# A change to a kernel

A Trainium2 kernel in Tile. Each change is traced through the code before it is run; then its result is given, and at the end why.

## The inputs

From the reference program:

~~~python
D_MODEL = 1024
BATCH = 1
SEQ = 1024
DEPTH = 2
CHUNK = 64
Q_BLOCK = 128
A_HEADS = 8
A_HEAD_DIM = 64
A_WIDTH = A_HEADS * A_HEAD_DIM
IDX_HEADS = 8
IDX_DIM = 64
TOPK_MAX = 256
B_WIDTH = 512
B_GROUPS = 8
SHORT_CONV = 3
C_WIDTH = 512
POOL_WINDOWS = (2, 4, 8, 16)
C_GROUPS = len(POOL_WINDOWS)
C_GROUP_DIM = C_WIDTH // C_GROUPS
D_HEADS = 8
D_NOPE = 64
D_ROPE = 32
D_V = 64
Q_LORA = 384
KV_LORA = 256
ROPE_BASE = 10000.0
D_FF = 2816
FFN_CONV = 3
LN_EPS = 1e-5
RMS_EPS = 1e-6
DN_ALPHA = (2 * DEPTH) ** 0.25
DN_BETA = (8 * DEPTH) ** -0.25
NEG = -1e30
EVEN_SIZES = (A_WIDTH, A_WIDTH, A_WIDTH, IDX_HEADS * IDX_DIM, IDX_DIM, IDX_HEADS,
              B_WIDTH, B_WIDTH, B_WIDTH)
EVEN_IN = sum(EVEN_SIZES)
EVEN_OUT = A_WIDTH + B_WIDTH
ODD_SIZES = (C_WIDTH, Q_LORA, KV_LORA, D_ROPE)
ODD_IN = sum(ODD_SIZES)
ODD_OUT = C_WIDTH + D_HEADS * D_V
N_EVEN = (DEPTH + 1) // 2
N_ODD = DEPTH // 2
kernel_name = "hybrid_streaming_dsa_shortconv_pool_mla"
~~~

The reference program's inputs, by name, type and shape:

~~~text
x: float32 [1, 1024, 1024]
c: float32 [1, 1024]
ada_w: float32 [2, 1024, 6144]
ada_b: float32 [2, 6144]
ln_mix_g: float32 [2, 1024]
ln_mix_b: float32 [2, 1024]
ln_ffn_g: float32 [2, 1024]
ln_ffn_b: float32 [2, 1024]
ev_w_in: float32 [1, 1024, 3656]
ev_conv_w: float32 [1, 3, 512]
ev_w_out: float32 [1, 1024, 1024]
od_w_in: float32 [1, 1024, 1184]
pool_w: float32 [1, 4, 128, 128]
pool_scale: float32 [1, 512]
q_norm_g: float32 [1, 384]
w_uq: float32 [1, 384, 768]
kv_norm_g: float32 [1, 256]
w_ukv: float32 [1, 256, 1024]
od_w_out: float32 [1, 1024, 1024]
ffn_w_up: float32 [2, 1024, 5632]
ffn_conv_w: float32 [2, 3, 5632]
ffn_w_down: float32 [2, 2816, 1024]
~~~

## The kernel

This version passes the check below. Parts that the changes do not touch are left out, as marked.

~~~python
import numpy as np
from contextlib import ExitStack
from copy import copy
from itertools import chain
import concourse.bass as bass
import concourse.tile as tile
from concourse import mybir
from concourse._compat import with_exitstack
F32 = mybir.dt.float32
F32R = mybir.dt.float32r
I32 = mybir.dt.int32
BF16 = mybir.dt.bfloat16
# ... lines 13 to 16 left out
P = 128
D = 1024
S = 1024
KD = D // P
HALF = 512
DEPTH = 2
D_FF = 2816
NPAIR = D_FF // P
GRP = NPAIR // 2
ALPHA = (2 * DEPTH) ** 0.25
LN_EPS = 1e-5
RMS_EPS = 1e-6
TOPK = 256
BIG = 1e30
LOWEST = -3e38
NEGMASK = -float(2 ** 100)
NH = 8
# ... lines 34 to 42 stand in the diff
    w = np.asarray(w)
    k = w.shape[0] // P
    return np.ascontiguousarray(
        w[:, cols].reshape(k, P, -1).transpose(1, 0, 2).reshape(P, -1)
    )
def _chan(v):
    v = np.asarray(v)
    return np.ascontiguousarray(v.reshape(-1, P).T)
def layout(inp):
    a = {}
    inp = {k: np.asarray(v) for k, v in inp.items()}
    a["xT"] = np.ascontiguousarray(inp["x"][0].T).reshape(KD, P, S)
    a["cT"] = _chan(inp["c"][0])
    a["ada_w"] = np.ascontiguousarray(
        inp["ada_w"].reshape(DEPTH, D, 6, KD, P).transpose(0, 2, 3, 4, 1)
    )
    a["c_row"] = np.ascontiguousarray(np.broadcast_to(inp["c"], (P, D)))
    a["ada_0"] = np.ascontiguousarray(
        inp["ada_w"][0, :, : 2 * D].reshape(KD, P, 2, KD, P).transpose(3, 1, 0, 2, 4)
    ).reshape(KD, P, KD, 2 * P)
    a["ada_b"] = _chan(inp["ada_b"])
    a["ln"] = np.concatenate(
        [_chan(inp[n]) for n in ("ln_mix_g", "ln_mix_b", "ln_ffn_g", "ln_ffn_b")], axis=1
    )
    r = np.arange
    w = inp["ev_w_in"][0]
# ... lines 69 to 75 left out
    a["w_ev"] = np.stack([_tiles(w, r(s, s + 128)) for s in starts])
    a["ev_conv"] = np.ascontiguousarray(
        inp["ev_conv_w"][0].reshape(3, 4, P).transpose(2, 1, 0)
    )
    a["w_evo"] = np.stack(
        [_tiles(inp["ev_w_out"][0], r(128 * i, 128 * i + 128)) for i in range(KD)]
    )
    w = inp["od_w_in"][0]
    a["w_od"] = np.stack([_tiles(w, r(128 * i, 128 * i + 128)) for i in range(9)])
    sw = np.concatenate([r(16, 32), r(0, 16)])
    a["w_kr"] = _tiles(w, np.concatenate([1152 + r(32), 1152 + sw]))
    a["pool_w"] = np.ascontiguousarray(inp["pool_w"][0])
    a["pool_s"] = _chan(inp["pool_scale"][0])
    a["lat_g"] = np.concatenate(
        [_chan(inp["q_norm_g"][0]), _chan(inp["kv_norm_g"][0])], axis=1
    )
    a["w_uq"] = np.stack(
        [
            _tiles(inp["w_uq"][0], np.concatenate([96 * h + r(96), 96 * h + 64 + sw]))
# ... lines 95 to 97 left out
    a["w_uk"] = np.stack(
        [
            _tiles(
                inp["w_ukv"][0],
                np.concatenate([256 * p + r(64), 256 * p + 128 + r(64)]),
# ... lines 103 to 106 left out
    a["w_uv"] = _tiles(
        inp["w_ukv"][0], np.concatenate([128 * h + 64 + r(64) for h in range(NH)])
    )
    a["w_odo"] = np.stack(
        [_tiles(inp["od_w_out"][0], r(128 * i, 128 * i + 128)) for i in range(KD)]
    )
    a["w_up"] = np.stack(
        [
            np.stack(
                [_tiles(inp["ffn_w_up"][l], r(128 * i, 128 * i + 128)) for i in range(2 * NPAIR)]
            )
            for l in range(DEPTH)
        ]
    )
    a["ffn_conv"] = np.stack(
        [
            np.ascontiguousarray(
                inp["ffn_conv_w"][l].reshape(3, 2 * NPAIR, P).transpose(2, 1, 0)
            )
            for l in range(DEPTH)
        ]
    )
    def pairs(w, k, d):
        k = np.concatenate([r(P * i, P * i + P) for i in k])
        return [
# ... lines 132 to 160 stand in the diff
    dist = -np.abs(p_ + 896 - j_).astype(f)
    dist = np.where((p_ < 64) & (j_ >= 960), f(-BIG), dist)
    a["c_dist"] = dist.astype(f)
    a["c_id"] = np.eye(P, dtype=f)
    blk = np.arange(2, 8)[None, :]
    limit = blk * 128 + 64 + 64 * (p_ >= 64)
    a["c_lim"] = np.concatenate([limit - (TOPK - 1), TOPK - (limit - (TOPK - 1))], axis=1).astype(f)
    a["c_bits"] = np.ascontiguousarray(
        np.broadcast_to(
            np.repeat((1 << np.arange(31)).astype(np.int32), 6)[None, :], (P, 31 * 6)
        )
    )
    slopes = np.array([2.0 ** (-(i + 1)) for i in range(NH)])
    a["c_qs"] = np.ascontiguousarray(
        np.repeat((64 ** -0.5 / slopes).reshape(4, 2), 64, axis=1).T.astype(f)
# ... lines 176 to 178 left out
    cs = np.concatenate([np.cos(ang), np.cos(ang), -np.sin(ang), np.sin(ang)], axis=0)
    a["c_rope"] = np.ascontiguousarray(
        np.concatenate([cs, 96 ** -0.5 * cs], axis=0).astype(f)
# ... lines 182 to 192 left out
def trunk(ctx, tc, t, out):
    nc = tc.nc
    V, A, G, T = nc.vector, nc.scalar, nc.gpsimd, nc.tensor
    def pool(name, bufs=1, side="left", space=None):
        if space is not None:
# ... lines 198 to 208 left out
    def defer(delay, fn):
        later.append((clock[0] + delay, len(later), fn))
        later.sort(key=lambda e: e[0])
    def tick():
        while later and later[0][0] <= clock[0]:
            later.pop(0)[2]()
    def drain():
        while later:
            later.pop(0)[2]()
    def load(dst, src, eng=None):
        (eng or nc.sync).dma_start(dst, src)
    def const(name, shape, dt=F32, src=None):
        c = cpool.tile(shape, dt, name=name)
        load(c, t[src or name])
# ... lines 223 to 230 left out
    def half(hf):
        return slice(hf * HALF, (hf + 1) * HALF)
    def split(hi, lo, src, lo_eng="dve"):
        A.copy(hi, src)
        (V if lo_eng == "dve" else G).tensor_tensor(lo, src, hi.bitcast(F32), ALU.subtract)
    def fetch(src, name):
        raw = wpool.tile([P, 1024], F32, tag="raw", name=f"raw_{name}", bufs=2)
        load(raw[:, : src.shape[-1]], src)
        return raw
    def divide(raw, n, name, lo_eng="dve"):
        hi = wpool.tile([P, 1024], F32R, tag="whi", name=f"whi_{name}")
        lo = wpool.tile([P, 1024], F32R, tag="wlo", name=f"wlo_{name}")
        split(hi[:, :n], lo[:, :n], raw[:, :n], lo_eng=lo_eng)
        return hi[:, :n], lo[:, :n]
    def weights(src, name, lo_eng="dve"):
        raw = fetch(src, name)
        with tc.high_priority(offset=AHEAD):
            return divide(raw, src.shape[-1], name, lo_eng)
    def mm3(ps, w, x, start, stop, more=False):
        (wh, wl), (xh, xl) = w, x
        T.matmul(ps, lhsT=wh, rhs=xh, start=start, stop=False, skip_group_check=more)
        T.matmul(ps, lhsT=wh, rhs=xl, start=False, stop=False, skip_group_check=more)
        T.matmul(ps, lhsT=wl, rhs=xh, start=False, stop=stop, skip_group_check=more)
        spend(3 * max(ps.shape[-1], 60) / 2400.0)
    def project(ps, w, m, xs):
        n = len(xs)
        for k in range(n):
            o = slice(k * m, (k + 1) * m)
            mm3(ps, (w[0][:, o], w[1][:, o]), xs[k], k == 0, k == n - 1)
        tick()
    ident = const("ident", [P, P], src="c_id")
    ones = wpool.tile([P, 1024], F32, tag="raw", name="ones", bufs=2)[:, :2]
# ... lines 263 to 265 left out
    cT = wpool.tile([P, 1024], F32, tag="raw", name="cT", bufs=2)[:, :KD]
    load(cT, t["cT"])
    ln = const("ln", [P, 8 * DEPTH * 4])
    cond = cpool.tile([P, KD], F32, name="cond")
    A.activation(cond, cT, AF.Silu)
# ... lines 271 to 274 left out
    mod = [cpool.tile([P, 6, KD], F32, name=f"mod{l}") for l in range(DEPTH)]
    def columns(hi, lo, n):
        ps = bank("cs")
        for j in range(n):
            for x in (hi, lo):
                T.matmul(
# ... lines 281 to 283 left out
                    start=x is hi,
                    stop=x is lo,
# ... lines 286 to 288 left out
    def bias_of(l, p):
        b = p.tile([P, 6, KD], F32, name=f"ada_b{l}", bufs=1)
        load(b, t["ada_b"][:, l * 48 : l * 48 + 48].rearrange("p (a b) -> p a b", b=KD))
# ... lines 292 to 297 left out
    class Modulation:
        def __init__(self, tp, bp, l, parts, n, bufs):
# ... lines 300 to 302 left out
            self.cond = tp.tile([P, D], F32, tag="cond", name=f"cond_row{l}", bufs=1)
            load(self.cond, t["c_row"])
            A.activation(self.cond, self.cond, AF.Silu)
            self.done = 0
        def step(self):
# ... lines 308 to 313 left out
            for e in range(D // n):
                o = slice(e * n, (e + 1) * n)
                raw = self.tp.tile([P, n], F32, tag="mod_raw", name="mod_raw", bufs=self.bufs)
# ... lines 317 to 332 left out
        f = cpool.tile([P, 4, KD], F32, tag="affine", name=name, bufs=2)
# ... lines 334 to 340 left out
    class Stream:
# ... lines 342 to 357 left out
        def row(self, tag, name, dt=F32):
            if tag == "mod_raw":
                return [self.rows.tile([P, HALF], dt, tag=tag, name=name, bufs=2) for _ in "01"]
            w = S + 2 if tag[0] == "u" else S
            x = self.rows.tile([P, w], dt, tag=tag, name=name, bufs=1 if tag == "cond" else 2)
            return [x[:, half(e)] for e in range(2)]
# ... lines 364 to 368 left out
        def xs(self, hf):
# ... lines 370 to 375 left out
    SQUARES = [(f"sq{e}", "ln_sq", 1) for e in range(2)] + [
        (tag, "ln_sq") for tag in ("sq", "sq", "xo", "xo", "h32", "h32")
    ]
    class Norm:
        def __init__(self, st, hf, gate, first=False, r=None):
# ... lines 381 to 390 left out
        def tile(self, tag, name, bufs=None):
            n = self.c.stop - self.c.start
            return self.st.tmp.tile([P, HALF], F32, tag=tag, name=name, bufs=bufs)[:, :n]
        def residual(self, dt, ps):
            xa = self.st.tmp.tile([P, HALF], F32, tag="xa", name="xa")
            if self.first:
                load(xa, t["xT"][dt, :, half(self.hf)])
                G.tensor_scalar(xa, xa, ALPHA, 0.0, ALU.mult, ALU.add)
            else:
                load(xa, xa_dram[self.hf, dt])
            self.r[dt] = self.st.r.tile([P, HALF], F32, tag="r", name="r")
            self.gated(dt, ps, xa)
        def more(self, dt, ps):
            self.gated(dt, ps, self.r[dt])
# ... lines 405 to 409 left out
        def add(self, n, order=range(KD)):
# ... lines 411 to 417 left out
        def mean(self):
# ... lines 419 to 422 left out
            if self.end:
                self.sq = []
                for dt in range(KD):
                    V.tensor_tensor(r[dt], r[dt], mean, ALU.subtract)
                    self.sq.append(self.tile(*SQUARES[dt]))
# ... lines 428 to 473 left out
    class Early:
# ... lines 475 to 479 left out
        def fetch(self):
            if not self.steps:
                return
            hf, dt = self.steps.pop(0)
            raw = self.pool.tile([P, 1024], F32, tag="raw", name=f"raw_{self.wsrc}_e", bufs=2)
            load(raw[:, :HALF], t[self.wsrc][dt][:, self.k0 * P : (self.k0 + 4) * P])
            load(raw[:, HALF:], t["xT"][dt, :, half(hf)] if self.first else xa_dram[hf, dt])
            self.loaded.append((hf, dt, raw))
        def prepare(self):
            if not self.loaded:
                return
            hf, dt, raw = self.loaded.pop(0)
            hi = wpool.tile([P, 1024], F32R, tag="whi", name=f"whi_{self.wsrc}_e")
            lo = wpool.tile([P, 1024], F32R, tag="wlo", name=f"wlo_{self.wsrc}_e")
            split(hi[:, :HALF], lo[:, :HALF], raw[:, :HALF])
            if self.first:
                G.tensor_scalar(raw[:, HALF:], raw[:, HALF:], ALPHA, 0.0, ALU.mult, ALU.add)
            self.ready.append((hf, dt, raw, hi, lo))
        def product(self):
            if self.ready:
                hf, dt, raw, hi, lo = self.ready[0]
                self.ps = bank("early")
                project(self.ps, (hi, lo), P, self.xs)
        def store(self):
            if self.ready:
                hf, dt, raw, hi, lo = self.ready.pop(0)
                xa, ps = raw[:, HALF:], self.ps
                V.scalar_tensor_tensor(xa, ps, self.gate[:, dt : dt + 1], xa, ALU.mult, ALU.add)
                load(xa_dram[hf, dt], xa)
        def stages(self):
            self.fetch()
            yield
            yield
            while self.loaded or self.ready:
                if self.loaded[0][1] == 0:
                    self.xs = []
                    yield from self.ysplit(self.loaded[0][0], self.xs)
                self.prepare()
                self.fetch()
                yield
                yield
                self.product()
# ... lines 522 to 524 left out
    def out_proj(st, wsrc, k0, ysplit, gate, f, first):
        for hf in range(2):
            ks = range(8) if hf else range(k0, k0 + 4)
            xs = ysplit(hf, ks)
            nm = Norm(st, hf, gate, first and hf)
            for dt in range(KD):
                src = t[wsrc][dt][:, ks[0] * P : (ks[-1] + 1) * P]
                w = weights(src, f"{wsrc}_{hf}_{dt}", lo_eng="pool" if hf else "dve")
                ps = bank("oproj")
                project(ps, w, P, xs)
                nm.residual(dt, ps)
# ... lines 536 to 538 left out
    class Ffn:
        def __init__(self, l, st, gate, f, dst, between):
# ... lines 541 to 543 left out
            with ExitStack() as s:
                self.bp = s.enter_context(pool(f"blk{l}", bufs=12))
                self.taps = self.bp.tile([P, 2 * NPAIR, 3], F32, name=f"taps{l}", bufs=1)
                load(self.taps, t["ffn_conv"][l])
                self.t2, self.t3, self.t4 = ([self.block(e) for _ in range(4)] for e in "234")
                self.cv = s.enter_context(pool(f"cv{l}", bufs=2))
# ... lines 550 to 552 left out
                with ExitStack() as f:
                    self.fx = f.enter_context(pool(f"fx{l}", bufs=2, space=PSUM))
                    with ExitStack() as u:
                        self.tmp = u.enter_context(pool(f"up{l}"))
                        self.strassen()
                    with ExitStack() as u:
                        self.tmp = u.enter_context(pool(f"dn{l}"))
# ... lines 560 to 564 left out
        def activate(self, pr, hf, us):
            y = []
            for n, (c, u) in enumerate(zip((pr, NPAIR + pr), us)):
                y.append(self.cv.tile([P, HALF], F32, tag=f"cv{n}", name="cv"))
# ... lines 569 to 576 left out
            return lambda eng=None: load(self.z[pr, :, half(hf)], y[0], eng)
        def plain(self):
            l, st = self.l, self.st
            with ExitStack() as s:
# ... lines 581 to 584 left out
                for hf in range(2):
                    xs = st.xs(hf)
                    if hf:
                        self.sums()
                    for pr in range(PLAIN):
                        last = hf and pr == PLAIN - 1
                        w, ps = [], []
                        for n in range(2):
                            c = pr + n * NPAIR
                            w.append(weights(t["w_up"][l, c], f"up{l}_{hf}_{c}", "pool" if hf else "dve"))
                            ps.append(bank("up"))
                            if not last:
                                self.part(ps[n], w[n], xs, PAIRED if hf else range(KD))
                        if last:
                            for ks in (range(4), range(4, 8)):
                                for n in range(2):
                                    self.part(ps[n], w[n], xs, ks)
                                if ks[0] == 0:
                                    self.first_sum()
                        us = []
                        for n in range(2):
# ... lines 606 to 610 left out
                            us.append(u)
# ... lines 612 to 614 left out
                        else:
                            self.stores.append(store)
        def part(self, ps, w, xs, ks):
            for n, k in enumerate(ks):
                o = slice(k * P, (k + 1) * P)
                mm3(
                    ps, (w[0][:, o], w[1][:, o]), xs[k],
                    n == 0 and k == 0, n == len(ks) - 1 and k == KD - 1,
                )
            tick()
        def sums(self):
            st = self.st
            self.t1 = []
            for k in range(4):
                b11, b21 = (st.tmp.tile([P, HALF], F32, tag="h32", name="blk") for _ in range(2))
                b12, b22 = st.kept[k], st.kept[k + 4]
                b = st.t[0].bitcast(F32)
                G.tensor_tensor(b11, b[:, 0, k], b[:, 1, k], ALU.add)
                G.tensor_tensor(b21, b[:, 0, k + 4], b[:, 1, k + 4], ALU.add)
                t1 = st.tmp.tile([P, HALF], F32, tag=("xa", "acc")[k // 2], name="t1")
                V.tensor_tensor(t1, b12, b11, ALU.subtract)
                V.tensor_tensor(b12, b22, b12, ALU.subtract)
                V.tensor_tensor(b22, b22, t1, ALU.subtract)
                G.tensor_tensor(b21, b21, b22, ALU.subtract)
                for dst, src in ((self.t2, b22), (self.t3, b12), (self.t4, b21)):
                    x = dst[k]
                    split(x[:, 0], x[:, 1], src, "pool" if dst is self.t4 else "dve")
                self.t1.append(t1)
        def first_sum(self):
            b = self.st.t[1]
            for k in range(4):
                split(b[:, 0, k], b[:, 1, k], self.t1[k])
        def room(self):
            for tag in ("cond", "mod_raw", "rawg", "rawg", "u0", "u0", "u1", "u1"):
                self.st.row(tag, "room")
            self.tmp.tile([P, HALF], F32R, tag="wh", name="room", bufs=4)
            self.tmp.tile([P, HALF], F32, tag="s", name="room", bufs=2)
        def fetch(self, n):
            if n >= NPAIR:
                self.fetch_down(n - NPAIR)
                return
            with tc.high_priority(offset=AHEAD):
                v = fetch(t["w_up"][self.l, n], f"upv{self.l}_{n}")
                if n == PLAIN:
                    g = fetch(t["w_up"][self.l, NPAIR + n], f"upg{self.l}_{n}")
                else:
                    g = self.st.rows.tile([P, 1024], F32, tag="rawg", name="rawg", bufs=2)
# ... lines 662 to 685 stand in the diff
                    hi = wpool.tile([P, 1024], F32R, tag="whi", name=f"whi_{name}s{self.l}_{n}")
                    lo = wpool.tile([P, 1024], F32R, tag="wlo", name=f"wlo_{name}s{self.l}_{n}")
                    split(hi[:, c1], lo[:, c1], s1)
                    G.tensor_tensor(s2, s1, v[:, c0], ALU.subtract)
                    split(hi[:, c0], lo[:, c0], s2)
                    G.tensor_tensor(g[:, c0], v[:, c0], g[:, c0], ALU.subtract)
                    G.tensor_tensor(v[:, c1], v[:, c1], s2, ALU.subtract)
                    self.w = {
                        "a11": (a[0][:, c0], a[1][:, c0]), "a12": (a[0][:, c1], a[1][:, c1]),
                        "s2": (hi[:, c0], lo[:, c0]), "s1": (hi[:, c1], lo[:, c1]),
                    }
                if step != 0:
                    self.w["s3"] = small(g[:, c0], "s3")
                    self.w["a22"] = small(g[:, c1], "a22")
                    self.w["s4"] = small(v[:, c1], "s4")
        def product(self, ps, w, b, start):
            n = len(b)
            for k in range(n):
                o = slice(k * P, (k + 1) * P)
                mm3(
                    ps, (w[0][:, o], w[1][:, o]), b[k], start and k == 0, k == n - 1,
                    more=not start,
                )
            tick()
        def strassen(self):
            l, st, tmp = self.l, self.st, self.tmp
            t2, t3, t4 = ([(x[:, 0], x[:, 1]) for x in y] for y in (self.t2, self.t3, self.t4))
            b11, b21 = st.xs(0)[:4], st.xs(0)[4:]
            t1, b22 = st.xs(1)[:4], st.xs(1)[4:]
            first, second = slice(2, HALF + 2), slice(HALF + 2, S + 2)
            product = self.product
            def out(dst, ps, add=False):
                with tc.high_priority(offset=AHEAD):
                    if add:
                        V.tensor_tensor(dst, ps, dst, ALU.add)
                    else:
                        A.copy(dst, ps)
            def inputs():
                return [
# ... lines 725 to 730 stand in the diff
            self.fetch(PLAIN + 1)
            for store in self.stores:
                store()
            self.stores = []
            prev = None
            def finish_gate(prev):
                x, z, w, u, pr = prev
                product(x, w["a22"], t4, False)
                out(u[1][:, first], x)
            def finish_value(prev):
                x, z, w, u, pr = prev
                product(z, w["s4"], b22, False)
                out(u[0][:, second], z, True)
                for hf in range(2):
                    self.activate(pr, hf, [e[:, hf * HALF : (hf + 1) * HALF + 2] for e in u])()
            for n in range(PLAIN, NPAIR):
                w = self.w
                u = u if n == PLAIN else inputs()
                end = n == NPAIR - 1
                x = self.fx.tile([P, HALF], F32, tag="x", name="up")
                product(x, w["a11"], b11, True)
                out(u[0][:, first], x)
                y = bank("up")
                product(y, w["a12"], b21, True)
                for e in u:
# ... lines 756 to 784 stand in the diff
                prev = x, z, w, u, n
# ... lines 786 to 836 stand in the diff
                for e, x in enumerate(self.st.row(tag, "r")):
                    load(x, xa_dram[hf, d + 4 * e])
# ... lines 839 to 857 stand in the diff
                product(x, w["a22"], b["t4"], False)
                self.add(0, d + 4, x)
            def finish_value(prev):
# ... lines 861 to 959 stand in the diff
                nm = Norm(self.st, hf, self.gate, r=self.res[hf])
                parts = [nm]
                if hf and last:
# ... lines 963 to 973 stand in the diff
    def ffn(l, st, gate, f, dst, between=None):
        Ffn(l, st, gate, f, dst, between)
    class Unit:
        def __init__(self, tmp, psum, i, scores_fn, peak_fn, weigh_fn, v_fn, out_fn):
            self.tmp, self.psum, self.i, self.w = tmp, psum, i, (i + 1) * P
            self.scores_fn, self.peak_fn, self.weigh_fn = scores_fn, peak_fn, weigh_fn
            self.v_fn, self.out_fn = v_fn, out_fn
        def scores(self):
            n = S if self.i >= 4 else HALF
            self.ps = self.psum.tile([P, n], F32, tag=f"s{n}", name="s", bufs=1)
            self.scores_fn(self.ps)
        def peak(self):
# ... lines 986 to 998 left out
        def normalise(self):
            pr = self.pr[:, : self.w]
            G.tensor_scalar(pr, pr, self.rs, 0.0, ALU.mult, ALU.add)
        def transpose(self):
            self.pt = []
            for c in range(0, self.i + 1, 4):
# ... lines 1005 to 1011 left out
                self.pt.append(pt[:, : m * P])
        def evacuate(self):
            for c, pt in enumerate(self.pt):
                n = pt.shape[-1]
                ph = self.tmp.tile([P, HALF], F32R, tag="ph", name="ph", bufs=3)
                pl = self.tmp.tile([P, HALF], F32R, tag="pl", name="pl", bufs=3)
                split(ph[:, :n], pl[:, :n], pt)
                self.pt[c] = (ph, pl)
        def values(self):
            self.yps = self.psum.tile([P, P], F32, tag="y", name="yps", bufs=1)
            vh, vl = self.v_fn()
            for j in range(self.i + 1):
                ph, pl = self.pt[j // 4]
                o = slice((j % 4) * P, (j % 4) * P + P)
                mm3(
# ... lines 1027 to 1031 left out
    def pipeline(units, tasks):
# ... lines 1033 to 1035 left out
        with tc.manual_schedule(engines={E.Activation, E.DVE, E.Pool}):
            k = 0
            while k < n + 6 or active:
# ... lines 1039 to 1048 left out
                active = [g for g in active if next(g, g) is None]
# ... lines 1050 to 1052 left out
                tick()
                k += 1
    def scores(ps, i, qhl, khl, rows):
        qc = slice(i * P, (i + 1) * P)
        w = (i + 1) * P
        for c in range(0, w, HALF):
            e = min(c + HALF, w)
            mm3(
# ... lines 1061 to 1066 left out
    def stack(dst, src, c, scale=None):
        for n in range(2):
            own, rest = slice(64 * n, 64 * n + 64), slice(64 - 64 * n, 128 - 64 * n)
            A.copy(dst[n][own, c], src[own])
            V.tensor_tensor(dst[n][rest, c], src[own], dst[n][own, c].bitcast(F32), ALU.subtract)
    def scores2(ps, i, q, kh, kl, rows):
        qc = slice(i * P, (i + 1) * P)
# ... lines 1074 to 1094 left out
    tmp = ipx.enter_context(pool("idxtmp", bufs=2, side="right"))
# ... lines 1096 to 1103 left out
    def start_load(k):
        raw = tmp0.tile([P, KD, 2 * P], F32, tag="ada0", name="ada0")
        load(raw, t["ada_0"][k])
        x = tmp.tile([P, S], F32, tag="rl", name="x")
        load(x, t["xT"][k], A)
        acc = tmp0.tile([P, 2 * P], F32, tag="acc0", name="acc0", bufs=2)
        V.tensor_scalar(acc, raw[:, 0], cond[:, 0:1], None, ALU.mult)
        for j in range(1, KD):
            V.scalar_tensor_tensor(acc, raw[:, j], cond[:, j : j + 1], acc, ALU.mult, ALU.add)
        hi = tmp0.tile([P, 2 * P], F32R, tag="hi0", name="hi0", bufs=2)
        lo = tmp0.tile([P, 2 * P], F32R, tag="lo0", name="lo0", bufs=2)
        split(hi, lo, acc)
        return x, hi, lo
    def start_mod(k, x, hi, lo):
        ps = columns(hi, lo, 2)
        for part in range(2):
            set_mod(0, part, slice(k, k + 1), ps[:, part : part + 1], bias0)
        A.activation(x, x, AF.Identity, bias=mod[0][:, 0, k : k + 1], scale=mod[0][:, 1, k : k + 1])
        for hf in range(2):
            split(h.t[hf][:, 0, k], h.t[hf][:, 1, k], x[:, half(hf)], "pool")
    w_first = [None] * 3
    first = [
# ... lines 1126 to 1130 left out
        for n, m, ps in first:
# ... lines 1132 to 1159 left out
    for hf in range(2):
        c = half(hf)
        ps = first[0][2][:, c]
# ... lines 1163 to 1173 left out
        for hf in range(2):
# ... lines 1175 to 1181 left out
    for _ in more_queries(2):
        pass
    ps = bank("wit")
# ... lines 1185 to 1190 left out
        return tmp.tile([P, S], F32, tag=tag, name=tag)
    class Projections:
# ... lines 1193 to 1200 left out
        def steps(self):
# ... lines 1202 to 1204 left out
            at = {"q": 20, "k": 24, "v": 4, "cg": 12, "xb": 16, "bg": 8}
            src = [t["w_ev"][at[nm] + m] for nm, m in kinds]
# ... lines 1207 to 1298 left out
    tmp = prj.enter_context(pool("prj", bufs=1, side="right"))
# ... lines 1300 to 1308 left out
    class Rows:
# ... lines 1310 to 1320 left out
        def exclude(self, j):
            _, d, w = self.blk[j]
# ... lines 1323 to 1326 left out
        def setup(self):
# ... lines 1328 to 1339 left out
            _, _, w = self.blk[2]
# ... lines 1341 to 1345 left out
        def signs(self):
            _, d, w = self.blk[2]
# ... lines 1348 to 1366 left out
        def step_up(self):
            _, d, w = self.blk[2]
# ... lines 1369 to 1399 left out
    for _ in range(LEAD):
# ... lines 1401 to 1432 left out
        for _ in products:
# ... lines 1434 to 1439 left out
    with ExitStack() as s:
        pp = s.enter_context(pool("pair", bufs=2, side="right"))
        tmp = s.enter_context(pool("att", bufs=3, side="right"))
        psum = s.enter_context(pool("att_ps", space=PSUM))
        pairs = {}
        def prepare(m):
            shapes = (("q", [P, S]), ("k", [P, S]), ("v", [P, 8, P]))
            for nm, shape in shapes:
                pairs[m, nm] = tuple(
                    pp.tile(shape, F32R, tag=nm + e, name=nm + e) for e in "hl"
                )
            for hf in range(2):
                c, r = half(hf), slice(4 * hf, 4 * hf + 4)
                for nm, o in (("q", c), ("k", c), ("v", r)):
                    src = {"q": q32[:, m, c], "k": k32[:, m, c]}.get(nm)
                    if src is None:
                        src = v32[:, r, m * P : (m + 1) * P]
                    hi, lo = pairs[m, nm]
                    split(hi[:, o], lo[:, o], src)
                    if m:
                        yield
# ... lines 1461 to 1490 left out
        early = Early("w_evo", 4, mod[0][:, 2], True, ysplit, wpool)
        for _ in prepare(0):
# ... lines 1493 to 1501 left out
    with ExitStack() as s:
        yp = s.enter_context(pool("ysp"))
        def ysplit(hf, ks):
            xs = []
# ... lines 1506 to 1516 left out
        for _ in range(3):
# ... lines 1518 to 1541 left out
    def rotate(dst, ps, a0, rtab0, c, tmp, tag1, tag2):
        t1 = tmp.tile([P, HALF], F32, tag=tag1, name="rot1", bufs=2)
        t2 = tmp.tile([P, HALF], F32, tag=tag2, name="rot2", bufs=1) if tag2 else h.spare("rot2")
# ... lines 1545 to 1549 left out
    with ExitStack() as s:
        tmp = s.enter_context(pool("odprj", bufs=1))
# ... lines 1552 to 1575 left out
        for hf in range(2):
            c = half(hf)
            xs = h.xs(hf)
# ... lines 1579 to 1639 left out
    with ExitStack() as s:
        vp = s.enter_context(pool("mlav", side="right"))
        pp = s.enter_context(pool("mlap", bufs=2, side="right"))
        tmp = s.enter_context(pool("mlat", bufs=2, side="right"))
# ... lines 1644 to 1740 left out
        def ysplit(hf, xs):
            for k in range(4):
                src = ycp.tile([P, HALF], F32, tag="ycl", name="ycl")
# ... lines 1744 to 1748 left out
        early = Early("w_odo", 0, mod[1][:, 2], False, ysplit, ycp)
# ... lines 1750 to 1755 left out
    with ExitStack() as s:
        yp = s.enter_context(pool("ysp2"))
        def ysplit2(hf, ks):
            xs = []
            for k in ks:
                src = yp.tile([P, HALF], F32, tag="ydl", name="ydl", bufs=6)
# ... lines 1762 to 1767 left out
    last = cpool.tile([P, 4, KD], F32, tag="affine", name="last", bufs=2)
# ... lines 1769 to 1791 left out
~~~

## The check

Each version is built for the chip and then run in the instruction-level simulator with its race detector on. The run must end, and the outputs must be finite and agree with the reference within bounds. A version can fail by a data race, a semaphore race, a deadlock, NaN or inf, wrong values, a read of memory that it has not written, or a refusal by the build. The simulator fills memory that was never written with NaN and refuses most reads of bytes that still belong to an earlier tile. Tile gives a tile its slot at its first write; tiles of one tag take their slots in the order in which the code first writes them, while other ready work may be reordered; a deadlock over slots is found when the kernel is built.

## Change 1, to the kernel above

~~~diff
--- before.py
+++ after.py
@@ -34,9 +34,16 @@
 AHEAD = 600
 PAIRED = (0, 4, 1, 5, 2, 6, 3, 7)
 PLAIN = 4
-GROUPS = ((0, 1, 2), (3, 4, 5), (6, 7, 8))
-REST = (9, 10)
+UNITS = [
+    (n % 4, range(*k))
+    for n, k in enumerate(
+        [(0, 1), (0, 2), (0, 3), (0, 3), (1, 4), (2, 5), (3, 6), (3, 6), (4, 7), (5, 8), (6, 8), (6, 8), (7, 8)]
+    )
+]
+REST = (8, 9, 10)
 SETS = ("b11", "b21", "b22", "t2", "t1", "t3", "t4")
+USED = ("b11", "b21", "t2", "t1", "t3", "t4", "b22")
+POOLED = ("t3", "t4")
 FILL = (1.4, 1.6)
 LEAD = 2
 def _tiles(w, cols):
@@ -132,29 +139,16 @@
             _tiles(w[o : o + GRP * P][k], r(P * e, P * e + P))
             for e in (d, d + 4) for o in (0, GRP * P)
         ]
-    a["w_dn"] = np.stack(
-        [
-            np.stack(
-                [
-                    np.stack(
-                        [
-                            np.concatenate(pairs(inp["ffn_w_down"][l], k, d), axis=1)
-                            for d in range(4)
-                        ]
-                    )
-                    for k in GROUPS
-                ]
-            )
-            for l in range(DEPTH)
-        ]
-    )
-    a["w_dr"] = np.stack(
-        [
-            np.stack(
-                [np.concatenate(pairs(inp["ffn_w_down"][l], REST, d), axis=1) for d in range(4)]
-            )
-            for l in range(DEPTH)
-        ]
+    a["w_dn"], a["w_dr"] = (
+        np.stack(
+            [
+                np.concatenate(
+                    [x for d, k in blocks for x in pairs(inp["ffn_w_down"][l], k, d)], axis=1
+                )
+                for l in range(DEPTH)
+            ]
+        )
+        for blocks in (UNITS, [(d, REST) for d in range(4)])
     )
     f = np.float32
     p_, j_ = np.arange(P)[:, None], np.arange(S)[None, :]
@@ -662,24 +656,29 @@
                     load(g, t["w_up"][self.l, NPAIR + n])
             self.raw = v, g
         def fetch_down(self, n):
-            if n < 4 * len(GROUPS):
-                w = t["w_dn"][self.l, n // 4, n % 4]
-                m = w.shape[-1] // 2
+            if n < len(UNITS):
+                m = 2 * P * len(UNITS[n][1])
+                o = sum(4 * P * len(k) for _, k in UNITS[:n])
                 with tc.high_priority(offset=AHEAD):
                     self.raw = [
-                        fetch(w[:, e * m : (e + 1) * m], f"dn{e}{self.l}_{n}") for e in range(2)
+                        fetch(t["w_dn"][self.l][:, o + e * m : o + (e + 1) * m], f"dn{e}{self.l}_{n}")
+                        for e in range(2)
                     ]
-        def prepare(self, n, name, m=HALF, step=None):
+        def prepare(self, n, name, step=None):
             (v, g), tmp = self.raw, self.tmp
+            size = HALF if name == "up" or step == 0 else 3 * P
+            m = HALF if name == "up" else P * len(UNITS[n][1])
             def small(src, name):
-                hi, lo = (tmp.tile([P, m], F32R, tag=f"w{e}", name=f"w{e}", bufs=4) for e in "hl")
+                hi, lo = (
+                    tmp.tile([P, size], F32R, tag=f"w{e}", name=f"w{e}", bufs=4)[:, :m] for e in "hl"
+                )
                 split(hi, lo, src)
                 return hi, lo
             c0, c1 = slice(0, m), slice(m, 2 * m)
-            with tc.high_priority(offset=AHEAD if m == HALF else 600):
+            with tc.high_priority(offset=AHEAD):
                 if step != 1:
-                    few = 1 if step is None and m < HALF else 2
-                    s = [tmp.tile([P, m], F32, tag="s", name="s", bufs=few) for _ in range(few)]
+                    few = 2 if size == HALF else 1
+                    s = [tmp.tile([P, size], F32, tag="s", name="s", bufs=few)[:, :m] for _ in range(few)]
                     s1, s2 = s[0], s[-1]
                     G.tensor_tensor(s1, g[:, c0], g[:, c1], ALU.add)
                     a = divide(v, 2 * m, f"{name}a{self.l}_{n}")
@@ -725,6 +724,8 @@
                     st.rows.tile([P, S + 2], F32, tag=f"u{n}", name="u", bufs=2) for n in range(2)
                 ]
             self.room()
+            self.slots()
+            self.res = [[None] * KD for _ in range(2)]
             u = inputs()
             self.fetch(PLAIN)
             self.prepare(PLAIN, "up")
@@ -756,29 +757,28 @@
                     V.memset(e[:, 0:2], 0.0)
                 out(u[0][:, first], y, True)
                 if end:
-                    self.operands(0, slice(0, 7))
+                    self.operands(0)
                 if prev:
                     finish_gate(prev)
                 product(x, w["s2"], t2, False)
                 out(u[0][:, second], x)
                 if end:
-                    self.prepare(0, "dn", P * len(GROUPS[0]), 0)
+                    self.prepare(0, "dn", 0)
                 else:
                     self.prepare(n + 1, "up")
                     self.fetch(n + 2)
                 if n == NPAIR - 2:
-                    self.open_group(0)
-                    self.inputs(0, st.row("cond", "z") + st.row("mod_raw", "z"))
-                    self.inputs(1, st.row("rawg", "z") + st.row("rawg", "z"))
+                    self.inputs(0, st.row("rawg", "z") + st.row("rawg", "z"))
+                    self.residual(0, "cond", "mod_raw")
                 if prev:
                     finish_value(prev)
                 if end:
-                    self.inputs(2, st.row("u0", "z") + st.row("u1", "z"))
+                    self.inputs(1, st.row("u0", "z") + st.row("u1", "z"))
                 z = bank("up")
                 product(z, w["s1"], t1, True)
                 if end:
-                    self.operands(1, slice(0, 7))
-                    self.operands(2, slice(0, 2))
+                    self.residual(1, "rawg", "rawg")
+                    self.operands(1)
                 product(x, w["s3"], t3, False)
                 out(u[1][:, second], x)
                 out(u[1][:, second], z, True)
@@ -786,51 +786,34 @@
                 if self.between is not None:
                     self.between(st.rows, self.tmp, n - PLAIN)
             finish_gate(prev)
-            self.operands(2, slice(2, 7))
-            self.res = [[None] * KD for _ in range(2)]
-            self.residual(0, "cond", "mod_raw")
-            self.residual(1, "rawg", "rawg")
             finish_value(prev)
             drain()
         def slots(self):
-            st = self.st
-            a, b = ([x[:, :, k] for k in range(KD)] for x in st.t)
-            t2, t3, t4 = ([x for x in y] for y in (self.t2, self.t3, self.t4))
-            early = [(x, True) for x in a]
-            return early + [(x, False) for x in t2 + b[:4] + t3 + t4 + b[4:]]
-        def open_group(self, g):
+            a, b = ([x[:, :, k] for k in range(KD)] for x in self.st.t)
+            x = a + self.t2 + b[:4] + self.t3 + self.t4 + b[4:]
             n = len(SETS)
-            if g == 0:
-                self.free, self.gone = self.slots(), []
-                self.sets = None
-                take = [self.free.pop(0) for _ in range(3 * n)]
-                jobs = [take[n * k : n * k + n] for k in range(3)]
-            else:
-                self.gone = [x for e in self.use for x in self.sets[e]]
-                first = self.free
-                jobs = [first, self.gone[0 : 2 * n : 2], self.gone[1 : 2 * n : 2]]
-                self.free = self.gone[2 * n :]
-            self.k = GROUPS[g]
-            self.next = {e: [jobs[k][i] for k in range(3)] for i, e in enumerate(SETS)}
-            self.raws = [None] * 3
-        use = ("b11", "b21", "t2", "t1", "t3", "t4", "b22")
+            self.room_k = [x[n * k : n * k + n] for k in range(4)]
+            self.at, self.raws = {}, {}
+            self.first_room = a[-1]
         def inputs(self, k, raw):
             self.raws[k] = raw
+            self.at[k] = dict(zip(SETS, self.room_k[k % 4]))
+            self.room_k[k % 4] = [self.at[k][e] for e in USED]
             with tc.high_priority(offset=AHEAD):
                 for n in range(4):
-                    load(raw[n], self.z[self.k[k] + n // 2 * GRP, :, half(n % 2)])
+                    load(raw[n], self.z[k + n // 2 * GRP, :, half(n % 2)])
                 G.tensor_tensor(raw[1], raw[3], raw[1], ALU.subtract)
-        def operands(self, k, which):
+        def operands(self, k, which=slice(0, 7)):
             b11, t3, b21, b22 = self.raws[k]
             src = {"b11": b11, "b21": b21, "b22": b22, "t2": b11, "t1": b22, "t3": t3, "t4": b21}
-            with tc.high_priority(offset=0):
+            with tc.high_priority(offset=AHEAD):
                 for e in SETS[which]:
-                    x = self.next[e][k][0]
-                    split(x[:, 0], x[:, 1], src[e])
+                    x = self.at[k][e]
+                    split(x[:, 0], x[:, 1], src[e], "pool" if e in POOLED else "dve")
                     if e == "b11":
-                        V.tensor_tensor(b11, t3, b11, ALU.add)
+                        G.tensor_tensor(b11, t3, b11, ALU.add)
                     elif e == "b22":
-                        V.tensor_tensor(b22, b22, b11, ALU.subtract)
+                        G.tensor_tensor(b22, b22, b11, ALU.subtract)
                         G.tensor_tensor(b21, b21, b11, ALU.subtract)
         def residual(self, d, *tags):
             for hf, tag in enumerate(tags):
@@ -839,19 +822,16 @@
                     self.res[hf][d + 4 * e] = x
         def add(self, hf, dt, ps):
             r = self.res[hf][dt]
-            with tc.high_priority(offset=600):
+            with tc.high_priority(offset=2 * AHEAD):
                 V.scalar_tensor_tensor(r, ps, self.gate[:, dt : dt + 1], r, ALU.mult, ALU.add)
         def down(self):
             l, st, tmp, product = self.l, self.st, self.tmp, self.product
-            zx = [self.cv.tile([P, HALF], F32, tag=f"cv{n % 2}", name="zx") for n in range(4)]
-            zx += [tmp.tile([P, HALF], F32, tag="zx", name="zx", bufs=4) for _ in range(4)]
-            def ring(n):
-                zx.extend(zx[:n])
-                del zx[:n]
-                return zx[-n:]
-            m = P * len(GROUPS[0])
-            self.prepare(0, "dn", m, 1)
+            raws = [[self.cv.tile([P, HALF], F32, tag=f"cv{n % 2}", name="zx") for n in range(4)]]
+            raws.append([tmp.tile([P, HALF], F32, tag="zx", name="zx", bufs=4) for n in range(4)])
+            self.prepare(0, "dn", 1)
             self.fetch_down(1)
+            self.inputs(2, raws[1])
+            self.operands(2)
             prev = None
             def finish_gate(prev):
                 x, z, w, b, d = prev
@@ -861,99 +841,79 @@
                 x, z, w, b, d = prev
                 product(z, w["s4"], b["b22"], False)
                 self.add(1, d, z)
-            for n in range(4 * len(GROUPS)):
-                g, d = divmod(n, 4)
-                if d == 0:
-                    self.sets = self.next
+            for n, (d, ks) in enumerate(UNITS):
                 w = self.w
-                b = {e: [(x[:, 0], x[:, 1]) for x, _ in self.sets[e]] for e in SETS}
+                b = {e: [(x[:, 0], x[:, 1]) for x in (self.at[k][e] for k in ks)] for e in SETS}
                 x = self.fx.tile([P, HALF], F32, tag="x", name="dn")
+                new = {1: 3, 4: 4, 5: 5, 6: 6, 8: 7}.get(n)
+                if new:
+                    self.operands(new, slice(0, 5))
                 product(x, w["a11"], b["b11"], True)
                 self.add(0, d, x)
                 y = bank("dn")
                 product(y, w["a12"], b["b21"], True)
                 self.add(0, d, y)
-                if d == 3:
-                    self.ahead(g + 1, 0)
                 if prev:
                     finish_gate(prev)
                 product(x, w["s2"], b["t2"], False)
                 self.add(1, d, x)
-                if n + 1 < 4 * len(GROUPS):
-                    self.prepare(n + 1, "dn", m)
+                if n + 1 < len(UNITS):
+                    self.prepare(n + 1, "dn")
                     self.fetch_down(n + 2)
+                if prev:
+                    finish_value(prev)
+                if new:
+                    self.operands(new, slice(5, 7))
+                coming = {0: 3, 3: 4, 4: 5, 5: 6, 7: 7}.get(n)
+                if coming:
+                    self.inputs(coming, raws[(coming + 1) % 2])
                 if n == 0:
                     self.residual(2, "u0", "u1")
                     self.residual(3, "u0", "u1")
-                if d == 2:
-                    self.more(g + 1, ring)
-                if d == 3:
-                    self.ahead(g + 1, 1)
-                if prev:
-                    finish_value(prev)
-                if d == 0:
-                    self.begin(g + 1, ring)
                 z = bank("dn")
                 product(z, w["s1"], b["t1"], True)
                 self.add(1, d + 4, z)
-                if d == 3:
-                    self.ahead(g + 1, 2)
                 product(x, w["s3"], b["t3"], False)
                 self.add(1, d + 4, x)
-                if d == 3:
-                    self.ahead(g + 1, 3)
+                self.left_over(n, raws)
                 prev = x, z, w, b, d
             finish_gate(prev)
-            self.left_over(1, ring)
             finish_value(prev)
-        def begin(self, g, ring):
-            if g < len(GROUPS):
-                self.open_group(g)
-                self.inputs(0, ring(4))
-                self.operands(0, slice(0, 7))
-                return
-            self.gone = [x for e in self.use for x in self.sets[e]]
-            room = [x for x, early in self.free + self.gone if not early]
-            self.room_x, self.room_w = (room[:4], room[12:16]), room[4:12]
-            self.x = [None, None]
-            self.left_over(0, ring)
-        def more(self, g, ring):
-            if g < len(GROUPS):
-                for k in (1, 2):
-                    self.inputs(k, ring(4))
-                return
-            self.left_weights(0)
-        def ahead(self, g, step):
-            if g < len(GROUPS):
-                if step == 0:
-                    for e in range(3):
-                        for k in (1, 2):
-                            self.operands(k, slice(e, e + 1))
-                elif step < 3:
-                    for k in (1, 2):
-                        self.operands(k, slice(2 + step, 3 + step))
-                else:
-                    for e in (5, 6):
-                        for k in (1, 2):
-                            self.operands(k, slice(e, e + 1))
-                return
-            if step < 3:
-                self.left_weights(step + 1)
-        def left_over(self, hf, ring):
-            raw = ring(4)
-            self.x[hf] = []
+            self.left_inputs(1, self.room_k[3], raws)
+        def left_over(self, n, raws):
+            if n == 8:
+                self.left_x, self.left_w = [None, None], {}
+                self.left_inputs(0, self.room_k[0], raws)
+            elif n == 9:
+                self.left_weights(0, self.room_k[1])
+            elif n == 11:
+                self.left_weights(2, self.room_k[2])
+        def left_inputs(self, hf, room, raws):
+            raw = raws[0] + raws[1]
+            self.left_x[hf] = []
             with tc.high_priority(offset=AHEAD):
                 for n, k in enumerate(REST + tuple(e + GRP for e in REST)):
                     load(raw[n], self.z[k, :, half(hf)])
-                    x = self.room_x[hf][n]
+                    x = room[n]
                     split(x[:, 0], x[:, 1], raw[n])
-                    self.x[hf].append((x[:, 0], x[:, 1]))
-        def left_weights(self, p):
-            with tc.high_priority(offset=AHEAD):
-                raw = fetch(t["w_dr"][self.l, p], f"dr{self.l}_{p}")
-                for e in range(2):
-                    x = self.room_w[2 * p + e]
-                    split(x[:, 0], x[:, 1], raw[:, half(e)])
+                    self.left_x[hf].append((x[:, 0], x[:, 1]))
+        def left_weights(self, d, room):
+            room = [x for x in room if x is not self.first_room]
+            m = 2 * P * len(REST)
+            for n in range(4):
+                e = d + n // 2 + n % 2 * 4
+                o = (2 * (d + n // 2) + n % 2) * m
+                xs = room[3 * (n // 2) : 3 * (n // 2) + 3]
+                with tc.high_priority(offset=AHEAD):
+                    raw = fetch(t["w_dr"][self.l][:, o : o + m], f"dr{self.l}_{e}")
+                    x, y = xs[n % 2 * 2], xs[1]
+                    split(x[:, 0], x[:, 1], raw[:, :HALF])
+                    c = slice(n % 2 * 2 * P, n % 2 * 2 * P + 2 * P)
+                    split(y[:, 0, c], y[:, 1, c], raw[:, HALF:m])
+                self.left_w[e] = [
+                    (z[:, 0, i * P : i * P + P], z[:, 1, i * P : i * P + P])
+                    for z, i in [(x, i) for i in range(4)] + [(y, n % 2 * 2 + i) for i in range(2)]
+                ]
         def rest(self):
             last = self.dst is not None
             for hf in range(2):
@@ -963,11 +923,12 @@
                     parts = [nm.part(slice(o, o + 256)) for o in (0, 256)]
                     parts[1].end = True
                 for p in parts:
+                    x = [(h[:, p.c], l[:, p.c]) for h, l in self.left_x[hf]]
                     for n, dt in enumerate(PAIRED):
-                        w = self.room_w[n]
                         ps = bank("dn")[:, : p.c.stop - p.c.start]
-                        x = [(h[:, p.c], l[:, p.c]) for h, l in self.x[hf]]
-                        self.product(ps, (w[:, 0], w[:, 1]), x, True)
+                        for k, w in enumerate(self.left_w[dt]):
+                            mm3(ps, w, x[k], k == 0, k == len(x) - 1)
+                        tick()
                         p.more(dt, ps)
                         p.add(n, PAIRED)
                     p.finish(self.f(), None if last else self.st, self.dst)
~~~

### Trace

1. Hunks in order.
   - Constants: `UNITS` (13 pairs of d and a k range), `REST = (8, 9, 10)`, `USED`, `POOLED`.
   - `layout`: `w_dn` and `w_dr` become flat [DEPTH, P, cols].
   - `fetch_down` and `prepare`: column offsets; tag `wh`/`wl` at 512 or 384 columns, `s`, `raw`.
   - `strassen`: `slots()` and `self.res` move up; the `inputs`, `residual` and `operands` calls move.
   - `slots`/`inputs`/`operands`: 28 slots in four rooms `room_k`, recycled as k%4, renamed in `USED` order.
   - `down`: loop over `UNITS`, tables `new` and `coming`, raws in two sets of four.
   - `left_over`, `left_inputs`, `left_weights`, `rest`: leftover activations and weights go into the rooms.

2. Coverage of k. The ranges by index are 0:{0}, 1:{0,1}, 2:{0-2}, 3:{0-2}, 4:{1-3}, 5:{2-4}, 6:{3-5}, 7:{3-5}, 8:{4-6}, 9:{5-7}, 10:{6,7}, 11:{6,7}, 12:{7}. For d=0 (units 0, 4, 8, 12) that gives 0, 1-3, 4-6, 7. For d=1 it gives 0-1, 2-4, 5-7. For d=2 and d=3 it gives 0-2, 3-5, 6-7. Each d covers 0..7 once, and `REST` adds 8..10, making 11 = GRP (NPAIR is 22). This closes.

3. Weight offsets. A unit holds four blocks of P*len(k) columns; `o = sum(4 * P * len(k) ...)` and `m = 2 * P * len` pick its halves. The widest half is 768 of the 1024 columns in `raw`. For `w_dr`, d takes 1536 columns and e=d or d+4 takes 768, as `o = (2 * (d + n // 2) + n % 2) * m` says. Its six blocks run o=0 and then GRP, the order of `REST + tuple(e + GRP ...)`. These agree.

4. `prepare` sizes. In `down`, step 1 and None give size 384, and `few` is 1, as the old code had for m=384. Step 0 runs in the `up` pool with 512 columns, two `s` tiles, the same as `room()`. No space grows here. With one `s` tile, s1 and s2 coincide: `split(hi[:, c1], lo[:, c1], s1)` precedes the in-place `G.tensor_tensor(s2, s1, ...)`. Pool operands are SBUF tiles, which GpSimd may touch.

5. First rooms. x = a(8)+t2(4)+b[:4]+t3+t4+b[4:] = 28 = 4*7. Room 0 is a0..a6, written by `operands(0)` after the final `b11` and `b21` products. Room 1 is a7, t2 and b0, b1, written after the s2 and s1 products of the last unit. Room 2 (b2, b3, t3, t40) is written in `down`, after the last `finish_gate`. Room 3 is written at unit 1. In code order every old reader comes earlier, and Tile draws the WAR waits. This closes.

6. Recycled rooms: is a set overwritten before its deferred readers? `finish_gate(prev)` reads `b["t4"]` and `finish_value(prev)` reads `b["b22"]` one iteration late. For k=4 at n=4, `operands(new, slice(0, 5))` writes b11, b21, b22, t2, t1. Through `USED` these are k=0's b11, b21, t2, t1, t3 slots, all consumed by unit 3. The old t4 and b22 slots are written by `slice(5, 7)` after `finish_value(prev)`. The same holds for 5 over 1 (last used in unit 4, n=5), 6 over 2 (unit 5, n=6) and 7 over 3 (unit 7, n=8). Room order therefore puts t4 at index 5 and b22 at index 6.

7. Raw sets. Set 1 takes k=2, then 4 (n=3) and 6 (n=5). Set 0 takes 3 (n=0), 5 (n=4) and 7 (n=7). Each is loaded after the previous k in that set has had `slice(5, 7)`: 3 finishes at n=1, 4 at n=4, 5 at n=5. This closes.

8. `left_over` at n=8. The call stands after the s3 product of unit 8 and before `prev = x, z, w, b, d`. It runs `self.left_inputs(0, self.room_k[0], raws)`. Room 0 is now k=4's slots in `USED` order, because `inputs(4)` renamed it. The loop has six entries, n=0..5, and writes `x = room[n]`. Thus room[5] = at[4]["t4"] receives z[10+11] = z[21], half 0. Does anything still read at[4]["t4"]? Unit 8 is k=4..6, and its `b` holds that slot. At n=9, `finish_gate(prev)` does `product(x, w["a22"], b["t4"], False)` with unit 8's b. The read is later in code order, so Tile makes it wait for the new write; it receives z[21] in place of k=4's t4. The sum is `add`ed to r[0][4].

9. `left_over` at n=9. `left_weights(0, self.room_k[1])` drops a7 (k=5's b11), leaving b21, t2, t1, t3, t4, b22. n=0..3 use room[0:3] and room[3:6], so room[4] (t4) and room[5] (b22) of k=5 take down-projection weights. Unit 9 (k=5..7) reads both at n=10 through `finish_gate` and `finish_value`. This corrupts both halves for d+4=5.

10. `left_over` at n=11. Room 2 holds k=6, last in unit 11; a7 is not there, so xs uses indices 0..5, and index 5 is t4. `finish_gate` of unit 11 at n=12 reads it. This is the third instance. `left_inputs(1, self.room_k[3])` after the loop is safe: both finishes of unit 12 precede it.

11. Could step 9 hang instead? The t4 read of unit 9 now waits for left-over `raw` tiles (two slots), behind unit 11's raws, and `w{e}` has four slots with three taken per unit. Slots also become free through unit 10's and 11's own s3, a22 and s4 products, which need no unit 9 result. If PE work may be reordered, those run and no closed cycle appears. The lines for `bank` and `wpool` sizes are left out, so a deadlock stays possible but is not forced.

12. `rest`. `self.left_w[dt]` has six pairs, `left_x` six, dt runs over `PAIRED`, and all eight e are filled (0, 4, 1, 5 and 2, 6, 3, 7). `y[:, 0, c]` and the index `n % 2 * 2 + i` agree. a7 is kept free of weights, so the half-0 finish writing `st` would not hit them. This closes.

13. Weighing. The certain fault is steps 8 to 10: t4 (and once b22) slots are refilled one iteration before their last products. Every access is ordered by Tile and the bytes are written and finite, so no race, NaN or unwritten read follows. The products simply use foreign operands of full magnitude, on every schedule, and the residual rows feeding the norm are wrong. Ranked second is a slot deadlock from step 11. The forecast is wrong values.

Verdict before the run: it gives wrong values (chance of passing: 4 in 100).

### Result

The version deadlocked.

~~~text
DeadlockException: Deadlock detected!
Tile last_18164 (needed by I-18165, InstTensorCopy from kernel.py::1730) is waiting for a slot of tag 'affine' of pool 'const' (bufs=2); all of that tag's slots are held by ff0_12490, fm1_17499.
Tile wh_11997 (needed by I-11999, InstTensorCopy from kernel.py::228) is waiting for a slot of tag 'wh' (without tag= or offset=, a tile's tag is its name) of pool 'dn0' (bufs=4); all of that tag's slots are held by wh_11867, wh_11871, wh_11989, wh_11993.
Tile raw_dn10_11_12003 (needed by I-12004, InstDMACopy from kernel.py::213) is waiting for a slot of tag 'raw' of pool 'w' (bufs=2); all of that tag's slots are held by raw_dn00_10_11875, raw_dn00_11_12001.
If the tiles on a line above must be live at the same time, raise bufs= for their tag or give some of them another tag.
  line 1749, in kernel: build(nc, arrays)
  line 1742, in build: with tile.TileContext(nc) as tc:
~~~

## Trying a fix

Steps 8 to 10 name the lines; step 11 missed the cycle. `raw_dn10_11` waits for `raw_dn00_10`, unit 10's `v`, which `small(v[:, c1], "s4")` reads last. That split likely fills `wh_11997`. Three `wh` tiles per unit make the holders `wh_11989` and `wh_11993` unit 10's, `wh_11867` and `wh_11871` unit 9's a22 and s4. Those wait for unit 9's finishes at n=10, which read t4 and b22 slots that `left_weights(0, ...)` refills at n=9. The refill needs `raw` tiles queued behind `raw_dn10_11`: a closed cycle. `last_18164` is downstream. The repair must put each refill after the owner unit's finishes, so all three indices in `left_over` move up by one. The call can stay, since it already follows both finishes of the previous unit.

~~~diff
--- before.py
+++ after.py
@@ -882,10 +882,10 @@
             self.left_inputs(1, self.room_k[3], raws)
         def left_over(self, n, raws):
-            if n == 8:
+            if n == 9:
                 self.left_x, self.left_w = [None, None], {}
                 self.left_inputs(0, self.room_k[0], raws)
-            elif n == 9:
+            elif n == 10:
                 self.left_weights(0, self.room_k[1])
-            elif n == 11:
+            elif n == 12:
                 self.left_weights(2, self.room_k[2])
         def left_inputs(self, hf, room, raws):
~~~

At 9, 10 and 12 the finishes of units 8, 9 and 11, the last users of k=4, 5 and 6, stand earlier in the code. `fetch_down(12)` at n=10 is the last unit fetch, so every `dr` tile queues behind it and no unit waits for one. No tile or byte is added. Both halves of the wrong-value fault go too. A second fault in the new rooms, hidden by the deadlock, is the remaining risk and looks small. Chance of passing: 85 in 100.

The patched version passed the check.

The pass confirms that the later refills remove the deadlock and leave the values within bounds; the patched version was not run on a chip. The patch cures the fault: each refill now stands after the late reads of its room. By the same reading, calling `left_over` right after `finish_value(prev)`, with the same new indices, would also serve, but that was not run. No run tested the three indices singly.

## Why change 1 failed

A refill of the same tile may stand in the code only after the last read of its old contents, because Tile keeps program order on its bytes: a read that comes later waits for the new write and receives it. When the refill's own staging tiles wait for that reader, no schedule exists.

Before the change the refills followed the `use` order, with `b22` last. `self.left_over(1, ring)`, for example, stood after `finish_gate(prev)`.

The early writes at n=8 and n=11 need not deadlock. `left_inputs` stages in tiles that `raws` already holds, and at n=11 `fetch_down(13)` loads nothing. They would still have given wrong values; neither was run alone.

On a chip. The build stops while the instructions are being ordered, so no program exists and nothing reaches a chip.

The trace in hindsight. Steps 8 to 10 found the right early writes, but step 11 went wrong. It said slots "also become free through unit 10's and 11's own s3, a22 and s4 products, which need no unit 9 result", and so, if PE work may be reordered, "no closed cycle appears".

It assumed that unit 10's s4 weights can be made. The count was at hand: `bufs=4`, three tiles per unit, written as s3, a22, s4. While unit 9 holds a22 and s4, two slots are open to unit 10, and its s4 must wait for one of unit 9's finishes or for unit 10's own s3 product. That product comes after both finishes in code order, and the message shows all four slots held; why it was not run ahead is not printed.

Its "three taken per unit" was never carried through to the `raw` slots, although `fetch_down(n + 2)` stands before `left_over`.

Step 13's claim of wrong values "on every schedule" and its ranking of the hang second both fall, since the build finds no schedule. Step 9 also misplaced the damage: `finish_gate` adds to half 0 of d+4=5, but `finish_value` does `self.add(1, d, z)`, which is half 1 of d=1.

To carry over. When a change refills a tile before a deferred read of it, also follow what the refill needs: if its staging tiles queue behind tiles that only the deferred read can release, the build deadlocks before any wrong value can arise. Count the held slots of each tag across both units.
